# Moving the low-part split of each stage's entry weight panel from the Vector engine to GpSimd, with its own semaphore

A Trainium2 kernel in raw Bass, reviewed for correctness before it was run.

## The reference

~~~python
import jax, jax.numpy as jnp
from jax import lax
import numpy as np
D_MODEL = 2048
BATCH = 1
SEQ = 256
DEPTH = 2
PLE_DIM = 256
RET_WIDTH = D_MODEL // 2
RET_HEADS = 4
RET_HEAD_DIM = RET_WIDTH // RET_HEADS
RET_CHUNK = 128
RET_ROT_BASE = 10000.0
ATT_HEAD_DIM = 64
ATT_WIDTH = D_MODEL - RET_WIDTH
ATT_HEADS = ATT_WIDTH // ATT_HEAD_DIM
ATT_KV_HEADS = ATT_HEADS // 8
KV_WIDTH = ATT_KV_HEADS * ATT_HEAD_DIM
WINDOW = 128
ROPE_THETA = 10000.0
MIX_WIDTH = RET_WIDTH + ATT_WIDTH
SPLIT_SIZES = [RET_WIDTH, RET_WIDTH, RET_WIDTH, RET_WIDTH, ATT_WIDTH, KV_WIDTH, KV_WIDTH]
IN_WIDTH = sum(SPLIT_SIZES)
SPLIT_POINTS = np.cumsum(SPLIT_SIZES)[:-1].tolist()
D_FF = 5632
CONV_WIDTH = 3
LN_EPS = 1e-5
GN_EPS = 1e-6
DEEPNORM_ALPHA = (2 * DEPTH) ** 0.25
DEEPNORM_BETA = (8 * DEPTH) ** -0.25
kernel_name = "hybrid_retention_swa_sink_deepnorm"
F32 = jnp.float32
def layer_norm(x, g, b):
    xf = x.astype(F32)
    mu = xf.mean(-1, keepdims=True)
    var = jnp.square(xf - mu).mean(-1, keepdims=True)
    y = (xf - mu) * lax.rsqrt(var + LN_EPS) * g.astype(F32) + b.astype(F32)
    return y.astype(x.dtype)
def rotary(x, positions, inv_freq):
    ang = positions.astype(F32)[..., None] * inv_freq
    cos = jnp.cos(ang)[:, :, None, :]
    sin = jnp.sin(ang)[:, :, None, :]
    x1, x2 = jnp.split(x.astype(F32), 2, axis=-1)
    return jnp.concatenate([x1 * cos - x2 * sin, x1 * sin + x2 * cos], axis=-1).astype(x.dtype)
def retention_chunkwise(q, k, v):
    B, S, H, dk = q.shape
    dv = v.shape[-1]
    C = RET_CHUNK
    N = S // C
    log_g = jnp.log1p(-jnp.exp2(-5.0 - jnp.arange(H, dtype=F32)))
    q = q.astype(F32).reshape(B, N, C, H, dk)
    k = k.astype(F32).reshape(B, N, C, H, dk) * (dk ** -0.5)
    v = v.astype(F32).reshape(B, N, C, H, dv)
    idx = jnp.arange(C, dtype=F32)
    diff = idx[:, None] - idx[None, :]
    decay = jnp.where(diff[None] >= 0, jnp.exp(log_g[:, None, None] * jnp.maximum(diff, 0.0)[None]), 0.0)
    scores = jnp.einsum('bnihd,bnjhd->bnhij', q, k) * decay
    inner = jnp.einsum('bnhij,bnjhe->bnihe', scores, v)
    q_decay = jnp.exp(log_g[None, :] * (idx[:, None] + 1.0))
    k_decay = jnp.exp(log_g[None, :] * (C - 1.0 - idx[:, None]))
    chunk_decay = jnp.exp(log_g * C)
    def step(state, inp):
        qc, kc, vc = inp
        cross = jnp.einsum('bihd,bhde->bihe', qc, state) * q_decay[None, :, :, None]
        state = state * chunk_decay[None, :, None, None] + jnp.einsum(
            'bjhd,bjhe->bhde', kc * k_decay[None, :, :, None], vc)
        return state, cross
    init = jnp.zeros((B, H, dk, dv), F32)
    _, cross = lax.scan(step, init, (jnp.moveaxis(q, 1, 0), jnp.moveaxis(k, 1, 0), jnp.moveaxis(v, 1, 0)))
    cross = jnp.moveaxis(cross, 0, 1)
    return (inner + cross).reshape(B, S, H, dv)
def head_group_norm(y, g, b):
    mu = y.mean(-1, keepdims=True)
    var = jnp.square(y - mu).mean(-1, keepdims=True)
    y = (y - mu) * lax.rsqrt(var + GN_EPS)
    B, S, H, dv = y.shape
    return y.reshape(B, S, H * dv) * g.astype(F32) + b.astype(F32)
def sliding_window_attention_sinks(q, k, v, sinks):
    B, S, Hq, d = q.shape
    Hkv = k.shape[2]
    G = Hq // Hkv
    W = WINDOW
    N = S // W
    qb = q.astype(F32).reshape(B, N, W, Hkv, G, d)
    def band(t):
        t = t.astype(F32)
        prev = jnp.pad(t, ((0, 0), (W, 0), (0, 0), (0, 0)))[:, :S].reshape(B, N, W, Hkv, d)
        return jnp.concatenate([prev, t.reshape(B, N, W, Hkv, d)], axis=2)
    kb = band(k)
    vb = band(v)
    blk = jnp.arange(N)[:, None, None]
    qi = jnp.arange(W)[None, :, None]
    kj = jnp.arange(2 * W)[None, None, :]
    delta = qi + W - kj
    mask = (delta >= 0) & (delta < W) & (blk * W - W + kj >= 0)
    s = jnp.einsum('bnihgd,bnjhd->bnhgij', qb, kb) * (d ** -0.5)
    s = jnp.where(mask[None, :, None, None], s, -jnp.inf)
    sink = sinks.astype(F32).reshape(Hkv, G)[None, None, :, :, None, None]
    m = jnp.maximum(s.max(-1, keepdims=True), sink)
    pr = jnp.exp(s - m)
    pr = pr / (pr.sum(-1, keepdims=True) + jnp.exp(sink - m))
    o = jnp.einsum('bnhgij,bnjhd->bnihgd', pr, vb)
    return o.reshape(B, S, Hq * d)
def causal_depthwise_conv(h, w, b):
    S = h.shape[1]
    hp = jnp.pad(h, ((0, 0), (CONV_WIDTH - 1, 0), (0, 0)))
    out = b
    for kk in range(CONV_WIDTH):
        out = out + hp[:, kk:kk + S] * w[kk]
    return out
def setup_inputs(seed: int = 0) -> dict:
    key = jax.random.key(seed)
    ks = jax.random.split(key, 20)
    nrm = jax.random.normal
    beta = DEEPNORM_BETA
    x = nrm(ks[0], (BATCH, SEQ, D_MODEL), F32)
    p = nrm(ks[1], (DEPTH, BATCH, SEQ, PLE_DIM), F32)
    positions = jnp.broadcast_to(jnp.arange(SEQ, dtype=jnp.int32)[None, :], (BATCH, SEQ))
    col_scale = jnp.concatenate([
        jnp.ones((2 * RET_WIDTH,), F32), jnp.full((RET_WIDTH,), beta, F32), jnp.ones((RET_WIDTH,), F32),
        jnp.ones((ATT_WIDTH + KV_WIDTH,), F32), jnp.full((KV_WIDTH,), beta, F32)])
    w_in = nrm(ks[2], (DEPTH, D_MODEL, IN_WIDTH), F32) * (D_MODEL ** -0.5) * col_scale
    w_out = nrm(ks[3], (DEPTH, MIX_WIDTH, D_MODEL), F32) * (MIX_WIDTH ** -0.5) * beta
    ret_norm_g = 1.0 + 0.02 * nrm(ks[4], (DEPTH, RET_WIDTH), F32)
    ret_norm_b = 0.02 * nrm(ks[5], (DEPTH, RET_WIDTH), F32)
    attn_sinks = nrm(ks[6], (DEPTH, ATT_HEADS), F32)
    ln1_g = 1.0 + 0.02 * nrm(ks[7], (DEPTH, D_MODEL), F32)
    ln1_b = 0.02 * nrm(ks[8], (DEPTH, D_MODEL), F32)
    w_ffn_up = nrm(ks[9], (DEPTH, D_MODEL, 2 * D_FF), F32) * (D_MODEL ** -0.5) * beta
    ffn_conv_w = nrm(ks[10], (DEPTH, CONV_WIDTH, 2 * D_FF), F32) * (CONV_WIDTH ** -0.5)
    ffn_conv_b = 0.02 * nrm(ks[11], (DEPTH, 2 * D_FF), F32)
    w_ffn_down = nrm(ks[12], (DEPTH, D_FF, D_MODEL), F32) * (D_FF ** -0.5) * beta
    ln2_g = 1.0 + 0.02 * nrm(ks[13], (DEPTH, D_MODEL), F32)
    ln2_b = 0.02 * nrm(ks[14], (DEPTH, D_MODEL), F32)
    w_ple_gate = nrm(ks[15], (DEPTH, D_MODEL, D_MODEL), F32) * (D_MODEL ** -0.5)
    b_ple_gate = 0.01 * nrm(ks[16], (DEPTH, D_MODEL), F32)
    w_ple_proj = nrm(ks[17], (DEPTH, PLE_DIM, D_MODEL), F32) * (PLE_DIM ** -0.5) * beta
    return {"x": x, "p": p, "positions": positions, "w_in": w_in, "w_out": w_out,
            "ret_norm_g": ret_norm_g, "ret_norm_b": ret_norm_b, "attn_sinks": attn_sinks,
            "ln1_g": ln1_g, "ln1_b": ln1_b, "w_ffn_up": w_ffn_up, "ffn_conv_w": ffn_conv_w,
            "ffn_conv_b": ffn_conv_b, "w_ffn_down": w_ffn_down, "ln2_g": ln2_g, "ln2_b": ln2_b,
            "w_ple_gate": w_ple_gate, "b_ple_gate": b_ple_gate, "w_ple_proj": w_ple_proj}
def reference(x, p, positions, w_in, w_out, ret_norm_g, ret_norm_b, attn_sinks, ln1_g, ln1_b,
              w_ffn_up, ffn_conv_w, ffn_conv_b, w_ffn_down, ln2_g, ln2_b, w_ple_gate, b_ple_gate,
              w_ple_proj):
    B, S, _ = x.shape
    ret_inv_freq = 1.0 / (RET_ROT_BASE ** jnp.linspace(0.0, 1.0, RET_HEAD_DIM // 2, dtype=F32))
    att_inv_freq = ROPE_THETA ** (-jnp.arange(0, ATT_HEAD_DIM, 2, dtype=F32) / ATT_HEAD_DIM)
    for i in range(DEPTH):
        proj = x @ w_in[i]
        rq, rk, rv, rg, aq, ak, av = jnp.split(proj, SPLIT_POINTS, axis=-1)
        rq = rotary(rq.reshape(B, S, RET_HEADS, RET_HEAD_DIM), positions, ret_inv_freq)
        rk = rotary(rk.reshape(B, S, RET_HEADS, RET_HEAD_DIM), positions, ret_inv_freq)
        ret = retention_chunkwise(rq, rk, rv.reshape(B, S, RET_HEADS, RET_HEAD_DIM))
        ret = jax.nn.silu(rg.astype(F32)) * head_group_norm(ret, ret_norm_g[i], ret_norm_b[i])
        aq = rotary(aq.reshape(B, S, ATT_HEADS, ATT_HEAD_DIM), positions, att_inv_freq)
        ak = rotary(ak.reshape(B, S, ATT_KV_HEADS, ATT_HEAD_DIM), positions, att_inv_freq)
        att = sliding_window_attention_sinks(aq, ak, av.reshape(B, S, ATT_KV_HEADS, ATT_HEAD_DIM),
                                             attn_sinks[i])
        mix = jnp.concatenate([ret, att], axis=-1).astype(x.dtype) @ w_out[i]
        x = layer_norm(DEEPNORM_ALPHA * x + mix, ln1_g[i], ln1_b[i])
        h = causal_depthwise_conv(x @ w_ffn_up[i], ffn_conv_w[i], ffn_conv_b[i])
        gate, up = jnp.split(h, 2, axis=-1)
        ffn = (jax.nn.silu(gate) * up) @ w_ffn_down[i]
        ple = (p[i] @ w_ple_proj[i]) * jax.nn.sigmoid(x @ w_ple_gate[i] + b_ple_gate[i])
        x = layer_norm(DEEPNORM_ALPHA * x + ffn + ple, ln2_g[i], ln2_b[i])
    return x
_drawn_inputs = setup_inputs
def setup_inputs(seed=0):
    import zlib
    import numpy as np
    out = dict(_drawn_inputs(seed))
    spreads = {}
    factors = {'ret_norm_g': 8.0,
     'ret_norm_b': 8.0,
     'attn_sinks': 25.517,
     'ffn_conv_b': 8.0,
     'b_ple_gate': 40.822}
    for name, (base, spread) in spreads.items():
        noise = np.random.default_rng([zlib.crc32(name.encode()), seed]).standard_normal(out[name].shape)
        drawn = base * np.exp(spread * noise) if base else spread * noise
        out[name] = __import__('jax').numpy.asarray(drawn.astype(out[name].dtype))
    for name, factor in factors.items():
        out[name] = (out[name] * factor).astype(out[name].dtype)
    return out
~~~

## The kernel before

This version passed the check below.

Parts that the change does not touch are left out, as marked.

~~~python
from contextlib import ExitStack, contextmanager
import numpy as np
import concourse.bass as bass
from concourse import mybir
F32 = mybir.dt.float32
F32R = mybir.dt.float32r
I32 = mybir.dt.int32
ALU = mybir.AluOpType
ACT = mybir.ActivationFunctionType
AX_X = mybir.AxisListType.X
P = 128
D_MODEL, SEQ, DEPTH, PLE_DIM = 2048, 256, 2, 256
D_FF = 5632
M = SEQ // P
KD = D_MODEL // P
RET_HEADS, RET_DIM = 4, 256
RET_WIDTH = RET_HEADS * RET_DIM
ATT_HEADS, ATT_KV, ATT_DIM = 16, 2, 64
ATT_WIDTH = ATT_HEADS * ATT_DIM
RQ, RK, RV, RG, AQ = (n * RET_WIDTH for n in range(5))
AK = AQ + ATT_WIDTH
AV = AK + ATT_KV * ATT_DIM
IN_WIDTH = AV + ATT_KV * ATT_DIM
FREQS = RET_DIM // 2 + ATT_DIM // 2
ALPHA = float((2 * DEPTH) ** 0.25)
LN_EPS, GN_EPS = 1e-5, 1e-6
MASKED = -3.0e38
PANEL = 2048
SLOTS = 4
BANK = 512
FF_GROUP = 4
FF_GROUPS = D_FF // P // FF_GROUP
KFF = D_FF // P
HALF_PANELS = 4
KV_AT, KV_PANELS = HALF_PANELS, 2
OUT_PANELS = KD
PLE_PANELS = PLE_DIM // P
UP_BODY = 8
GATE_GROUPS = D_MODEL // BANK
GATE_PANELS = KD
# ... lines 41 to 44 left out
IN_HALVES = AK // 512
OUT_AT = made(IN_HALVES - 1)
GATE_AT = OUT_AT + OUT_PANELS
PLE_AT = GATE_AT + GATE_PANELS
UP_AT = PLE_AT + PLE_PANELS
DOWN_AT = UP_AT + FF_GROUPS * UP_BODY
PANELS = DOWN_AT + KFF
COPIES = M * (1 + IN_HALVES)
AQK_BANKS = 5
UNITS = M * ATT_KV * 2
TAPS = 2 * FF_GROUPS
BANKS_MADE = 2 * 7
PLE_MADE = 7
T_BANK = {(0, 0): 0, (0, 1): 1, (1, 0): 4, (1, 1): 5, (0, 2): 6, (1, 2): 7, (0, 3): 0, (1, 3): 1}
T_ORDER = list(T_BANK)
T_COUNT = 2 * len(T_ORDER)
FIRST_ORDER = [(m, q) for q in range(4) for m in range(M)]
Z_ON_VECTOR = [(1, 0), (0, 2), (0, 3)]
GATE_BANKS = (2, 4, 6, 0)
HALVES = [first + n for first in (AQ, RQ, RK, RG, RV) for n in (0, 512)]
MADE = [made(q) for q in range(IN_HALVES)]
STEPS = OUT_AT + 8
AQ_MADE, RQ_MADE, RK_MADE, RG_MADE, RV_MADE = MADE[1::2]
ANGLES = (3, 4, 5)
TABLES = 6
APPLY = (3, 4, 5, 6)
GATE_APPLY = (5, 6, 7, 9)
AQK_TRANSPOSE = {AQ_MADE + 2: (0, 1), AQ_MADE + 3: (2, 3), AQ_MADE + 4: (4,)}
AQK_PSUM = (4, 5, 6, 7, 6)
UNIT_START = AQ_MADE + 4
SCORES, MAXIMA, EXPONENTIALS, NORMALISE, TRANSPOSE_P, TAKE_P, ATTEND, TAKE_O = 0, 1, 2, 3, 3, 4, 4, 5
RQK_TRANSPOSE = {RG_MADE - 4: (0, 1), RG_MADE - 3: (4, 5), RG_MADE - 2: (2, 3), RG_MADE - 1: (6, 7)}
RET_SCORES = RG_MADE
SILU = RG_MADE + 1
RET_PV = (RG_MADE + 4, RV_MADE)
KEYS = 7
MULTIPLY = (8, AQ_MADE, 15, 19, 23, 27)
ADD = (9, AQ_MADE + 1, 17, 21, 25, 29)
RQK_ORDER = [n for pair in RQK_TRANSPOSE.values() for n in pair]
RET_PSUM = (2, 3, 6, 7)
# ... lines 85 to 104 left out
P_PSUM = 6
SCALE = 160
TWO_PI = 6283185307179586476925286766559005768394338798750 * 2 ** SCALE // 10 ** 48
PERIODS = 4096
# ... lines 109 to 116 left out
COARSE = angle_parts(TWO_PI * PERIODS, (8, 1, -6, -13, -20, -27, -34))
FINE = angle_parts(TWO_PI, (-9, -21, -33))
ROUND = 1.5 * 2.0 ** 23
def build(nc, a, out):
    with ExitStack() as ctx:
        def sb(name, shape, dt=F32):
            return ctx.enter_context(nc.sbuf_tensor(name, shape, dt))
        def sem(name):
            return ctx.enter_context(nc.semaphore(name))
# ... lines 126 to 129 left out
        pT_lo = sb("pT_lo", [P, PLE_PANELS, SEQ], F32R)
        w_hi = sb("w_hi", [P, SLOTS, PANEL], F32R)
        w_lo_at = nc.sbuf_base
        w_lo = sb("w_lo", [P, SLOTS, PANEL], F32R)
        raw = nc.alloc_sbuf_tensor_at("raw", [P, SLOTS, PANEL], F32, offset=w_lo_at)
        vec = sb("vec", [P, 2, D_MODEL])
        scratch = sb("scratch", [P, 6656])
# ... lines 137 to 143 left out
        small = sb("small", [P, 128])
        ln_cols = sb("ln_cols", [P, 4, DEPTH, KD])
        xT_hi, xT_lo = xT[:, :, 0, :], xT[:, :, 1, :]
        proj = work[:, 0:M * IN_WIDTH].rearrange("p (m c) -> p m c", m=M)
# ... lines 148 to 176 left out
        ln_moments = small[:, 96:100].rearrange("p (m s) -> p m s", m=M)
        rstd = small[:, 100:102]
        mean_off = small[:, 102:104]
        eps = small[:, 104:105]
        unused = small[:, 105:106]
        ret_moments = small[:, 0:16].rearrange("p (m h s) -> p m h s", m=M, h=RET_HEADS)
        ret_stats = small[:, 16:22]
        ret_rstd = small[:, 24:32].rearrange("p (m h) -> p m h", m=M)
        row_max = [small[:, 54 + 4 * u:58 + 4 * u] for u in range(2)]
        neg_max = [small[:, 62 + 4 * u:66 + 4 * u] for u in range(2)]
        sink_gap = [small[:, 70 + 4 * u:74 + 4 * u] for u in range(2)]
        row_sum = [small[:, 78 + 4 * u:82 + 4 * u] for u in range(2)]
        conv_group = small[:, 0:32].rearrange("p (k h c) -> p k h c", k=4, h=2)
        ps = ctx.enter_context(nc.psum_tensor("ps", [P, 8, BANK], F32))
        raw_arrived = [sem(f"raw_arrived{s}") for s in range(SLOTS)]
        hi_split = sem("hi_split")
        panels_split = sem("panels_split")
        panels_used = sem("panels_used")
        banks_made = sem("banks_made")
        x_loaded = {(m, q): sem(f"x_loaded{m}{q}") for m in range(M) for q in range(4)}
        first_arrived = [sem(f"first_arrived{c}") for c in range(4)]
        first_hi = sem("first_hi")
        first_lo = sem("first_lo")
        ident_loaded = sem("ident_loaded")
        consts_loaded = sem("consts_loaded")
        freq_loaded = sem("freq_loaded")
        p_loaded = sem("p_loaded")
        sinks_loaded = sem("sinks_loaded")
        ret_vec_loaded = sem("ret_vec_loaded")
        ln_vec_loaded = sem("ln_vec_loaded")
        ple_vec_loaded = sem("ple_vec_loaded")
        conv_loaded = sem("conv_loaded")
        stored = sem("stored")
        angles_reduced = sem("angles_reduced")
        tables_made = sem("tables_made")
        cols_loaded = sem("cols_loaded")
        cols_transposed = sem("cols_transposed")
# ... lines 214 to 289 left out
        def columns(l, norm):
            ln, row = (0, l) if norm else (1, l - 1)
            return ln_cols[:, 2 * ln, row, :], ln_cols[:, 2 * ln + 1, row, :]
        def stand_alone(eng):
            eng.sem_inc(waits_met, 1)
        block = ctx.enter_context(nc.Block())
        @block.sync
        def _(sp):
            def load(l, at, i, step, src, shape):
                s = at % SLOTS
                k, w = shape
                sp.wait_ge(panels_used, layered(l, PANELS, at + 1) + i * step)
                stand_alone(sp)
                sp.dma_start(raw[:, s, :].rearrange("p (k w) -> p k w", k=k),
                             src.rearrange("(k p) w -> p k w", p=P)).then_inc(raw_arrived[s], 16)
            def in_half(l, q):
# ... lines 306 to 316 left out
            def load_first():
                load_x(0, 0)
                for c in range(4):
                    sp.dma_start(raw[:, 0, c * 512:(c + 1) * 512],
                                 a["w_in"][0, c * P:(c + 1) * P, HALVES[0]:HALVES[0] + 512]).then_inc(first_arrived[c], 16)
                load_x(1, 0)
                load_x(0, 1)
            sp.dma_start(ident[:, :], a["c_ident"]).then_inc(ident_loaded, 16)
            load_first()
            for l in range(DEPTH):
                in_half(l, 0)
                for n in range(KV_PANELS):
# ... lines 329 to 331 left out
                for n in range(8):
                    row, col = RET_WIDTH + (n % 4) * 256, (n // 4) * 1024
                    load(l, OUT_AT + n, 0, 0, a["w_out"][l, row:row + 256, col:col + 1024], (2, 1024))
                for n in range(8, OUT_PANELS):
                    load(l, OUT_AT + n, 0, 0, a["w_out"][l, (n - 8) * P:(n - 7) * P, :], (1, D_MODEL))
                for n in range(GATE_PANELS):
                    row, col = (n % 4) * 512, (n // 4) * 512
                    load(l, GATE_AT + n, 0, 0, a["w_ple_gate"][l, row:row + 512, col:col + 512], (4, 512))
                for n in range(PLE_PANELS):
                    load(l, PLE_AT + n, 0, 0, a["w_ple_proj"][l, n * P:(n + 1) * P, :], (1, D_MODEL))
                with sp.Fori(0, FF_GROUPS) as i:
                    for j in range(UP_BODY):
                        load(l, UP_AT + j, i, UP_BODY,
                             a["w_ffn_up"][l, (j % 4) * 512:(j % 4 + 1) * 512,
                                           bass.ds(i * 512 + (j // 4) * D_FF, 512)], (4, 512))
                with sp.Fori(0, KFF // 4) as i:
                    for j in range(4):
                        load(l, DOWN_AT + j, i, 4, a["w_ffn_down"][l, bass.ds(i * 512 + j * P, P), :], (1, D_MODEL))
            for m in range(M):
                for half in range(2):
                    cols = slice(half * 1024, half * 1024 + 1024)
                    sp.wait_ge(out_ready, 2 * m + half + 1)
                    sp.dma_start(out[0, m * P:(m + 1) * P, cols], xt[:, m, cols]).then_inc(stored, 16)
            sp.wait_ge(stored, 16 * 2 * M)
        @block.gpsimd
        def _(pool):
            def everywhere(dst, row, signal):
                pool.dma_start(dst, row.to_broadcast([P, row.shape[1]])).then_inc(signal, 16)
            pool.dma_start(freq, a["c_freq"].to_broadcast([P, FREQS])).then_inc(freq_loaded, 16)
            for m in range(M):
                pool.dma_start(position[:, m:m + 1],
                               a["positions"][0, m * P:(m + 1) * P].rearrange("(p o) -> p o", o=1)).then_inc(freq_loaded, 16)
            for l in range(DEPTH):
                if l:
                    pool.wait_ge(sums_taken, 2 * l)
                else:
                    pool.wait_ge(raw_arrived[1], 16)
                stand_alone(pool)
                if l == 0:
                    pool.dma_start(band[:, :], a["c_band"]).then_inc(consts_loaded, 16)
                pool.dma_start(p_tok, a["p"][l, 0].rearrange("(m p) c -> p m c", p=P)).then_inc(p_loaded, 16)
                everywhere(sinks[:, :], a["attn_sinks"][l:l + 1, :], sinks_loaded)
                if l == 0:
                    for n, name in enumerate(("ln1_g", "ln1_b", "ln2_g", "ln2_b")):
                        for row in range(DEPTH):
                            first = (n * DEPTH + row) * KD
                            pool.dma_start(ln_rows[first:first + KD, :],
                                           a[name][row].rearrange("(k p) -> k p", p=P)).then_inc(cols_loaded, 16)
                if l:
                    pool.wait_ge(x_applied, 2 * l)
                else:
                    pool.wait_ge(panels_used, SLOTS + 8)
                stand_alone(pool)
                everywhere(vec[:, 0, 0:RET_WIDTH], a["ret_norm_g"][l:l + 1, :], ret_vec_loaded)
                everywhere(vec[:, 0, RET_WIDTH:], a["ret_norm_b"][l:l + 1, :], ret_vec_loaded)
                pool.dma_start(vec[:, 1, 1024:], a["c_decay"]).then_inc(ret_vec_loaded, 16)
                for gated_pair in ret_gated:
                    pool.wait_ge(gated_pair, l + 1)
                stand_alone(pool)
                everywhere(vec[:, 1, :], a["ln1_g"][l:l + 1, :], ln_vec_loaded)
                everywhere(vec[:, 0, :], a["ln1_b"][l:l + 1, :], ln_vec_loaded)
                for k in range(3):
                    pool.dma_start(conv_rows[0:2 * KFF, k, :],
                                   a["ffn_conv_w"][l, k].rearrange("(c f) -> c f", f=P)).then_inc(conv_loaded, 16)
                pool.dma_start(conv_rows[0:2 * KFF, 3, :],
                               a["ffn_conv_b"][l].rearrange("(c f) -> c f", f=P)).then_inc(conv_loaded, 16)
                pool.wait_ge(ret_transposed, layered(l, 4, 4))
                stand_alone(pool)
                everywhere(ple_bias, a["b_ple_gate"][l:l + 1, :], ple_vec_loaded)
                pool.wait_ge(x_applied, 2 * l + 1)
                stand_alone(pool)
                everywhere(vec[:, 1, :], a["ln2_g"][l:l + 1, :], ln_vec_loaded)
                everywhere(vec[:, 0, :], a["ln2_b"][l:l + 1, :], ln_vec_loaded)
        @block.scalar
        def _(act):
            link = Chain(act, act_step)
            def split(l, at, i=0, step=0):
                loads = layered(l, PANELS // SLOTS, at // SLOTS + (at % SLOTS != 0))
                act.wait_ge(raw_arrived[at % SLOTS], (loads + i * (step // SLOTS)) * 16)
                nc.scalar.copy(w_hi[:, at % SLOTS, :], raw[:, at % SLOTS, :]).then_inc(hi_split, 1)
            def used(l, n):
                return layered(l, PANELS, n + SLOTS)
            def take_z(l, norm, m, q):
                n = T_ORDER.index((m, q))
                gains, offsets = columns(l, norm)
                act.wait_ge(transposed, nth(l, norm, m, q))
                act.wait_ge(cols_made, 1)
                if n >= 2:
                    act.wait_ge(xT_lo_done, nth(l, norm, *T_ORDER[n - 2]))
                for c in range(4):
                    k = 4 * q + c
                    last = nc.scalar.activation(z[:, n % 2, c, :], transposed_part(m, q)[:, c, :], ACT.Identity,
# ... lines 424 to 443 left out
            def enter(l, norm, at):
# ... lines 445 to 465 left out
                take_hi(l, norm, 1, 3)
            act.sem_inc(proj_copied, 1)
            for l in range(DEPTH):
                def take_kv():
                    act.wait_ge(panels_used, used(l, KV_AT + KV_PANELS))
# ... lines 471 to 531 left out
                if l == 0:
                    take_hi(l, 0, 0, 0)
                    for c in range(4):
                        act.wait_ge(first_arrived[c], 16)
                        nc.scalar.copy(w_hi[:, 0, c * 512:(c + 1) * 512],
                                       raw[:, 0, c * 512:(c + 1) * 512]).then_inc(first_hi if c < 3 else hi_split, 1)
                    take_hi(l, 0, 1, 0)
                    take_hi(l, 0, 0, 1)
# ... lines 540 to 661 left out
                nc.scalar.activation(unused, ident[:, 0:1], ACT.Sqrt)
                if l < DEPTH - 1:
                    split(l + 1, 0)
                    split(l + 1, 1)
# ... lines 666 to 669 left out
        def _(dve):
            link = Chain(dve, dve_step)
            tt, ts, stt = nc.vector.tensor_tensor, nc.vector.tensor_scalar, nc.vector.scalar_tensor_tensor
            def used(l, n):
                return layered(l, PANELS, n + SLOTS)
            def split(l, at, i=0, step=0):
                dve.wait_ge(hi_split, layered(l, PANELS, at + 1) + i * step)
                tt(w_lo[:, at % SLOTS, :], raw[:, at % SLOTS, :],
                   w_hi[:, at % SLOTS, :].bitcast(F32), ALU.subtract).then_inc(panels_split, 1)
            def residual(l, stage, m, n, factor):
                b = 4 * m + n
                if b < 7:
                    dve.wait_ge(banks_made, layered(l, BANKS_MADE, 7 * stage + b + 1))
                else:
                    dve.wait_ge(panels_used, used(l, (GATE_AT, PANELS)[stage]))
                part = xt[:, m, n * BANK:(n + 1) * BANK]
                link(stt(part, part, factor, ps[:, b, :], ALU.mult, ALU.add))
# ... lines 687 to 700 left out
                    dve.wait_ge(xT_lo_done, nth(l, norm, *T_ORDER[n - 2]))
                dve.wait_ge(transposed, nth(l, norm, m, q))
                for c in range(4):
                    k = 4 * q + c
                    last = ts(z[:, n % 2, c, :], transposed_part(m, q)[:, c, :], gains[:, k:k + 1], offsets[:, k:k + 1],
                              ALU.mult, ALU.add)
                last.then_inc(z_made, 1)
            def take_lo(l, norm, m, q):
                dve.wait_ge(xT_hi_done, nth(l, norm, m, q))
                whole = transposed_part(m, q) if l == norm == 0 else z[:, T_ORDER.index((m, q)) % 2, :, :]
                tt(part_of_x(xT_lo, m, q), whole, part_of_x(xT_hi, m, q).bitcast(F32),
                   ALU.subtract).then_inc(xT_lo_done, 1)
            def take(l, norm, m, q):
                if (m, q) in Z_ON_VECTOR:
                    take_z(l, norm, m, q)
                take_lo(l, norm, m, q)
            def enter(l, norm, at, factor):
                before, stage = (l, 0) if norm else (l - 1, 1)
                for n in range(4):
                    residual(before, stage, 0, n, factor)
                statistics(before, stage, 0)
                for n in range(4):
                    residual(before, stage, 1, n, factor)
                take_lo(l, norm, 0, 0)
                statistics(before, stage, 1)
                dve.sem_inc(sums_taken, 1)
                take_lo(l, norm, 0, 1)
                take(l, norm, 1, 0)
                split(l, at + 1)
                take(l, norm, 1, 1)
                take(l, norm, 0, 2)
                split(l, at + 2)
                take(l, norm, 1, 2)
                take(l, norm, 0, 3)
                split(l, at + 3)
                take(l, norm, 1, 3)
            def apply(nth_norm, step):
# ... lines 738 to 740 left out
                if step == 3:
                    dve.sem_inc(x_applied, 1)
            dve.sem_inc(gate_summed, 1)
            dve.sem_inc(up_summed, 1)
            nc.vector.memset(eps, LN_EPS)
            def turns(dst, src, turn):
                link(ts(dst, src, 1.0 / turn, ROUND, ALU.mult, ALU.add))
                link(ts(dst, dst, ROUND, None, ALU.subtract))
            def less(k, part):
                link(stt(angle, k, -part, angle, ALU.mult, ALU.add))
# ... lines 751 to 772 left out
            for l in range(DEPTH):
                if l == 0:
                    take_lo(l, 0, 0, 0)
                    for c in range(4):
                        cols = slice(c * 512, (c + 1) * 512)
                        dve.wait_ge(*((first_hi, c + 1) if c < 3 else (hi_split, 1)))
                        tt(w_lo[:, 0, cols], raw[:, 0, cols], w_hi[:, 0, cols].bitcast(F32),
                           ALU.subtract).then_inc(first_lo if c < 3 else panels_split, 1)
                    take_lo(l, 0, 1, 0)
                    take_lo(l, 0, 0, 1)
# ... lines 783 to 792 left out
                def maxima(n):
# ... lines 794 to 806 left out
                    ts(neg_max[u], row_max[u], -1.0, None, ALU.mult)
                    tt(sink_gap[u], sink, row_max[u], ALU.subtract).then_inc(max_done, 1)
                def normalise(n):
                    u, keys = n % 2, P * (1 + n // 4)
# ... lines 811 to 871 left out
                def ret_normalise(pair):
# ... lines 873 to 875 left out
                    for m in range(M):
                        for h in (2 * pair, 2 * pair + 1):
                            y = ret_y[:, m, h * RET_DIM:(h + 1) * RET_DIM]
                            last = ts(y, y, ret_moments[:, m, h, 0:1], ret_rstd[:, m, h:h + 1], ALU.subtract, ALU.mult)
                    link(last)
                def take_ret_transposed(pair):
                    for b in (2 * pair, 2 * pair + 1):
                        dve.wait_ge(ret_hi, layered(l, 4, b + 1))
                        tt(xT_lo[:, 2 * b:2 * b + 2, :], chunks(RET_PSUM[b]),
                           xT_hi[:, 2 * b:2 * b + 2, :].bitcast(F32), ALU.subtract).then_inc(ret_lo, 1)
                def split_attention(j):
                    dve.wait_ge(att_hi, layered(l, 4, j + 1))
                    part = xT_hi[:, 8 + 2 * j:10 + 2 * j, :].rearrange("p c (m t) -> p c m t", m=M)
                    tt(xT_lo[:, 8 + 2 * j:10 + 2 * j, :].rearrange("p c (m t) -> p c m t", m=M),
                       attT[:, 2 * j:2 * j + 2, :, :], part.bitcast(F32), ALU.subtract).then_inc(att_lo, 1)
                def take_p():
                    dve.wait_ge(pT_hi_done, l + 1)
                    tt(pT_lo[:, :, :].rearrange("p k t -> p (k t)"), ps[:, P_PSUM, :],
                       pT_hi[:, :, :].rearrange("p k t -> p (k t)").bitcast(F32), ALU.subtract).then_inc(pT_lo_done, 1)
                dve.wait_ge(consts_loaded, 16)
                dve.wait_ge(sinks_loaded, layered(l, 16, 16))
                for s in range(3, STEPS):
# ... lines 898 to 910 left out
                    for q in range(6):
                        if s == MULTIPLY[q]:
                            rotate_half(q)[0]()
                        if s == ADD[q]:
                            rotate_half(q)[1]()
                            if q:
                                dve.sem_inc(att_rotated if q == 1 else ret_rotated, 1)
                    if (n := unit(s, NORMALISE)) is not None:
                        normalise(n)
# ... lines 920 to 924 left out
                        dve.wait_ge(ret_sigmoid, layered(l, 1, 1))
                        g = proj[:, :, RG:AQ]
                        link(tt(g, g, ret_sig, ALU.mult))
                    if s == SILU + 2:
                        ret_gain(ret_sig, vec[:, 0, RET_WIDTH:])
                    if s == SILU + 3:
                        ret_gain(proj[:, :, RG:AQ], vec[:, 0, 0:RET_WIDTH])
                    for pair in range(2):
                        if s == RET_PV[pair] + 1:
                            ret_statistics(pair)
                        if s == RET_PV[pair] + 2:
                            ret_normalise(pair)
                            ret_gate(pair)
                    if s in (RV_MADE - 1, RV_MADE):
                        for j in (2 * (s - RV_MADE + 1), 2 * (s - RV_MADE + 1) + 1):
                            split_attention(j)
                    if s == RV_MADE + 2:
                        take_ret_transposed(0)
                for n in range(8, OUT_PANELS):
                    split(l, OUT_AT + n + 1)
                enter(l, 1, GATE_AT, ALPHA)
                def take_gate(g):
                    dve.wait_ge(panels_used, used(l, GATE_AT + 4 * g + 4))
                    dve.wait_ge(ple_vec_loaded, layered(l, 16, 16))
                    cols = slice(g * BANK, (g + 1) * BANK)
                    for m in range(M):
                        tt(gate_sums[:, m, cols], ps[:, GATE_BANKS[g] + m, :], ple_bias[:, cols],
                           ALU.add).then_inc(gate_taken, 1)
                for n in range(3, GATE_PANELS):
                    split(l, GATE_AT + n + 1)
                    if n % 4 == 0:
                        take_gate(n // 4 - 1)
                    if n in GATE_APPLY:
                        apply(2 * l + 1, GATE_APPLY.index(n))
                split(l, PLE_AT + 1)
                take_gate(GATE_GROUPS - 1)
                def set_taps(half, i):
                    link(nc.vector.tensor_copy(conv_group[:, :, half, :],
                                               conv[:, :, bass.ds(i * FF_GROUP + half * KFF, FF_GROUP)]))
                    dve.sem_inc(conv_group_set, 1)
                def convolve(half, p, i, taps=True):
                    group = work[:, bass.ds(i * (FF_GROUP * SEQ), FF_GROUP * SEQ)]
                    if p == 0:
                        for c in (0, 2):
                            dve.wait_ge(x_lo_copied, layered(l, 4 * FF_GROUPS, 2 * half + c // 2 + 1) + i * 4)
                            stand_alone(dve)
                            link(tt(summed[:, c:c + 2, :], ps[:, 4 - 4 * half + c:6 - 4 * half + c, 0:SEQ],
                                    x_lo_part[:, c:c + 2, :], ALU.add))
                        dve.sem_inc((gate_summed, up_summed)[half], 1)
                    elif p < 3:
                        dve.wait_ge(conv_begun, layered(l, 4 * FF_GROUPS, 2 * half + p) + i * 4)
# ... lines 976 to 984 left out
                        if p == 2 and half == 0:
                            dve.sem_inc(gate_conv, 1)
                    else:
                        if taps:
                            set_taps(1 - half, i + half)
                        if half == 0:
                            dve.wait_ge(gate_sigmoid, layered(l, FF_GROUPS, 1) + i)
                            stand_alone(dve)
                        link(tt(group, group, tmp[half], ALU.mult))
                dve.wait_ge(conv_copied, layered(l, 1, 1))
                set_taps(0, 0)
                def times_gate(m, half):
# ... lines 997 to 1003 left out
                    link(tt(gate, ps[:, 4 * m + 2 * half:4 * m + 2 * half + 2, :], gate, ALU.mult))
                    dve.sem_inc(ple_taken, 1)
                def finish_ple(m):
                    stt(xt[:, m, :], xt[:, m, :], ALPHA, gate_sums[:, m, :], ALU.mult, ALU.add)
# ... lines 1008 to 1017 left out
                split(l, UP_AT + 4)
                stand_alone(dve)
                with link.loop(FF_GROUPS - 1, UP_LINKS) as i:
                    for j in range(UP_BODY):
                        split(l, UP_AT + 4 + j + 1, i, UP_BODY)
                        convolve(j // 4, j % 4, i)
                def down_step(j, i):
                    split(l, DOWN_AT + j, i, 4)
                    dve.wait_ge(g_hi, layered(l, KFF, j + 1) + i * 4)
                    tt(xT_lo[:, j % 4, :], work[:, bass.ds(i * (4 * SEQ) + j * SEQ, SEQ)],
                       xT_hi[:, j % 4, :].bitcast(F32), ALU.subtract).then_inc(g_split, 1)
                for j in range(4):
                    if j < 3:
                        split(l, DOWN_AT - 4 + j + 1)
                    else:
                        down_step(0, 0)
                    convolve(0, j, FF_GROUPS - 1)
                for j in range(4):
                    if j == 0:
                        convolve(1, 0, FF_GROUPS - 1)
                    down_step(j + 1, 0)
                    if j:
                        convolve(1, j, FF_GROUPS - 1, taps=False)
                stand_alone(dve)
                with dve.Fori(1, KFF // 4 - 1) as i:
                    for j in range(4):
                        down_step(j + 1, i)
                for j in range(3):
                    down_step(j + 1, KFF // 4 - 1)
                if l < DEPTH - 1:
                    split(l + 1, 0)
            def finish(m, half):
                x = xt[:, m, half * 1024:half * 1024 + 1024]
                dve.wait_ge(ln_vec_loaded, 32 * 2 * DEPTH)
                link(stt(x, x, ln_moments[:, m, 0:1], vec[:, 1, half * 1024:half * 1024 + 1024], ALU.subtract, ALU.mult))
                stt(x, x, rstd[:, m:m + 1], vec[:, 0, half * 1024:half * 1024 + 1024], ALU.mult,
                    ALU.add).then_inc(out_ready, 1)
            l = DEPTH - 1
            for n in range(4):
                residual(l, 1, 0, n, 1.0)
            statistics(l, 1, 0)
            finish(0, 0)
            residual(l, 1, 1, 0, 1.0)
            residual(l, 1, 1, 1, 1.0)
            finish(0, 1)
            residual(l, 1, 1, 2, 1.0)
            residual(l, 1, 1, 3, 1.0)
            statistics(l, 1, 1)
            finish(1, 0)
            finish(1, 1)
        @block.tensor
        def _(pe):
            mm = nc.tensor.matmul
            def columns_by_tokens(l, at, i, first_bank, first_chunk, first, last):
                s = at % SLOTS
                def weights(k, c):
                    return slice(k * 512 + c * P, k * 512 + (c + 1) * P)
                def high(k):
                    x = xT[:, first_chunk + k, :, :].rearrange("p s t -> p (s t)")
                    for c in range(FF_GROUP):
                        done = mm(ps[:, first_bank + c, :], w_hi[:, s, weights(k, c)], x, start=first and k == 0,
                                  stop=last and k == 3)
                    return done
                def low(k):
                    for c in range(FF_GROUP):
                        done = mm(ps[:, first_bank + c, 0:SEQ], w_lo[:, s, weights(k, c)], xT_hi[:, first_chunk + k, :],
                                  start=False, stop=False, skip_group_check=True)
                    return done
                pe.wait_ge(hi_split, layered(l, PANELS, at + 1) + i * UP_BODY)
                for k in range(4 - last):
                    high(k)
                pe.wait_ge(panels_split, layered(l, PANELS, at + 1) + i * UP_BODY)
                for k in range(4):
                    done = low(k)
# ... lines 1092 to 1094 left out
            def panel(l, at, i, step, products, show=None, ends=True):
                pe.wait_ge(panels_split, layered(l, PANELS, at + 1) + i * step)
                for at_product, (bank, hi, lo, x_hi, x_lo, first, last, wait) in enumerate(products):
                    if wait:
# ... lines 1099 to 1106 left out
            def tokens_by_columns(s, k_chunks, width, x_slots, banks, first, last, xh=xT_hi, xl=xT_lo,
# ... lines 1108 to 1110 left out
                for k in range(k_chunks):
                    for m, n in order:
                        lo, hi = k * width + n * BANK, k * width + min(width, (n + 1) * BANK)
                        x = (slice(None), x_slots[k], slice(m * P, (m + 1) * P))
                        found.append((banks(m, n)[:, 0:hi - lo], w_hi[:, s, lo:hi], w_lo[:, s, lo:hi], xh[x], xl[x],
                                      first and k == 0, last and k == k_chunks - 1, waits.get((m, n))))
                return found
# ... lines 1118 to 1124 left out
                for c in range(4):
                    k = 4 * q + c
                    last = transpose(ps[:, T_BANK[m, q], c * P:(c + 1) * P], xt[:, m, k * P:(k + 1) * P])
                last.then_inc(transposed, 1)
            def square(l, at, j, m, kind, first=False, last=False, waits=()):
                s = (at + j) % SLOTS
                x, w = {"hi hi": (xT_hi, w_hi), "lo hi": (xT_lo, w_hi), "hi lo": (xT_hi, w_lo)}[kind]
                for c in range(4):
                    if waits:
                        pe.wait_ge(*waits[c])
                    done = mm(ps[:, 2 + m, :], x[:, 4 * j + c, m * P:(m + 1) * P], w[:, s, c * 512:(c + 1) * 512],
                              start=first and c == 0, stop=last and c == 3)
                return done
            def enter(l, norm, at):
                def go(j, m):
                    pe.wait_ge(hi_split, layered(l, PANELS, at + j + 1))
                    pe.wait_ge(xT_hi_done, nth(l, norm, m, j))
                    if j == 0:
                        pe.wait_ge(panels_split, layered(l, PANELS, at + 1))
                        square(l, at, 0, m, "hi lo", first=True)
                    square(l, at, j, m, "hi hi")
                    pe.wait_ge(xT_lo_done, nth(l, norm, m, j))
                    done = square(l, at, j, m, "lo hi")
                    if j == 0 and m == 1:
                        done.then_inc(panels_used, 1)
                def low(j):
                    pe.wait_ge(panels_split, layered(l, PANELS, at + j + 1))
                    square(l, at, j, 0, "hi lo", last=j == 3)
                    square(l, at, j, 1, "hi lo", last=j == 3).then_inc(panels_used, 1)
                def over(*parts):
                    for m, q in parts:
                        transpose_x(l, norm, m, q)
                if l == norm == 0:
                    over((0, 0))
                    pe.wait_ge(xT_hi_done, 1)
                    square(l, at, 0, 0, "hi hi", first=True, waits=[(first_hi, c + 1) for c in range(3)] + [(hi_split, 1)])
                    over((1, 0))
                    pe.wait_ge(xT_lo_done, 1)
                    square(l, at, 0, 0, "lo hi")
                    over((0, 1))
                    square(l, at, 0, 0, "hi lo", waits=[(first_lo, c + 1) for c in range(3)] + [(panels_split, 1)])
                    go(0, 1)
                    over((1, 1), (0, 2))
# ... lines 1168 to 1189 left out
            def wide(l, at, slot, first, last, i=0, step=0, xh=xT_hi, xl=xT_lo, order=None, waits={}, show=None, ends=True):
                panel(l, at, i, step,
                      tokens_by_columns(at % SLOTS, 1, D_MODEL, [slot], lambda m, n: ps[:, 4 * m + n, :],
                                        first, last, xh, xl, order, waits), show, ends)
            pe.sem_inc(panels_used, SLOTS)
            pe.wait_ge(ident_loaded, 16)
            for n in range(6):
                transpose(ps[:, 3, 0:P], ident[:, :])
            for l in range(DEPTH):
                if l == 0:
                    enter(l, 0, 0)
# ... lines 1201 to 1205 left out
                if l == 0:
                    pe.wait_ge(cols_loaded, 16 * 4 * DEPTH)
                    transpose(ps[:, 7, 0:P], ln_rows).then_inc(cols_transposed, 1)
                def transpose_aqk(n):
# ... lines 1210 to 1397 left out
UP_LINKS = 2 * (2 + 2 * 2 + 1 + 1)
# ... lines 1399 to 1414 left out
def kernel(**inputs):
# ... lines 1416 to 1419 left out
    for name, value in [*inputs.items(), *constants().items()]:
        value = np.ascontiguousarray(value)
        arrays[f"in_{name}"] = value
        aps[name] = nc.dram_tensor(f"in_{name}", value.shape, mybir.dt.from_np(value.dtype), kind="ExternalInput").ap()
    out = nc.dram_tensor("out_x", (1, SEQ, D_MODEL), F32, kind="ExternalOutput").ap()
# ... lines 1425 to 1428 left out
~~~

## The change

At the entry of each later projection stage the Vector engine is busy with residual sums and layer-norm statistics. The change takes the subtraction that makes the low half of that stage's first weight panel off its queue. GpSimd, otherwise only issuing DMAs, runs `split_entry` once the high half is ready and signals `entry_split`, on which TensorE waits before its first "hi lo" product. The Vector engine adds one to `panels_split` in `enter`, so the running panel numbering holds for all other panels.

~~~diff
--- before.py
+++ after.py
@@ -191,8 +191,9 @@
         raw_arrived = [sem(f"raw_arrived{s}") for s in range(SLOTS)]
         hi_split = sem("hi_split")
         panels_split = sem("panels_split")
         panels_used = sem("panels_used")
+        entry_split = sem("entry_split")
         banks_made = sem("banks_made")
         x_loaded = {(m, q): sem(f"x_loaded{m}{q}") for m in range(M) for q in range(4)}
         first_arrived = [sem(f"first_arrived{c}") for c in range(4)]
         first_hi = sem("first_hi")
@@ -356,8 +357,13 @@
         @block.gpsimd
         def _(pool):
             def everywhere(dst, row, signal):
                 pool.dma_start(dst, row.to_broadcast([P, row.shape[1]])).then_inc(signal, 16)
+            def split_entry(l, at):
+                pool.wait_ge(hi_split, layered(l, PANELS, at + 1))
+                stand_alone(pool)
+                nc.gpsimd.tensor_tensor(w_lo[:, at % SLOTS, :], raw[:, at % SLOTS, :],
+                                        w_hi[:, at % SLOTS, :].bitcast(F32), ALU.subtract).then_inc(entry_split, 1)
             pool.dma_start(freq, a["c_freq"].to_broadcast([P, FREQS])).then_inc(freq_loaded, 16)
             for m in range(M):
                 pool.dma_start(position[:, m:m + 1],
                                a["positions"][0, m * P:(m + 1) * P].rearrange("(p o) -> p o", o=1)).then_inc(freq_loaded, 16)
@@ -397,12 +403,15 @@
                                a["ffn_conv_b"][l].rearrange("(c f) -> c f", f=P)).then_inc(conv_loaded, 16)
                 pool.wait_ge(ret_transposed, layered(l, 4, 4))
                 stand_alone(pool)
                 everywhere(ple_bias, a["b_ple_gate"][l:l + 1, :], ple_vec_loaded)
+                split_entry(l, GATE_AT)
                 pool.wait_ge(x_applied, 2 * l + 1)
                 stand_alone(pool)
                 everywhere(vec[:, 1, :], a["ln2_g"][l:l + 1, :], ln_vec_loaded)
                 everywhere(vec[:, 0, :], a["ln2_b"][l:l + 1, :], ln_vec_loaded)
+                if l < DEPTH - 1:
+                    split_entry(l + 1, 0)
         @block.scalar
         def _(act):
             link = Chain(act, act_step)
             def split(l, at, i=0, step=0):
@@ -715,8 +724,9 @@
                     take_z(l, norm, m, q)
                 take_lo(l, norm, m, q)
             def enter(l, norm, at, factor):
                 before, stage = (l, 0) if norm else (l - 1, 1)
+                dve.sem_inc(panels_split, 1)
                 for n in range(4):
                     residual(before, stage, 0, n, factor)
                 statistics(before, stage, 0)
                 for n in range(4):
@@ -939,9 +949,9 @@
                         for j in (2 * (s - RV_MADE + 1), 2 * (s - RV_MADE + 1) + 1):
                             split_attention(j)
                     if s == RV_MADE + 2:
                         take_ret_transposed(0)
-                for n in range(8, OUT_PANELS):
+                for n in range(8, OUT_PANELS - 1):
                     split(l, OUT_AT + n + 1)
                 enter(l, 1, GATE_AT, ALPHA)
                 def take_gate(g):
                     dve.wait_ge(panels_used, used(l, GATE_AT + 4 * g + 4))
@@ -1043,10 +1053,8 @@
                     for j in range(4):
                         down_step(j + 1, i)
                 for j in range(3):
                     down_step(j + 1, KFF // 4 - 1)
-                if l < DEPTH - 1:
-                    split(l + 1, 0)
             def finish(m, half):
                 x = xt[:, m, half * 1024:half * 1024 + 1024]
                 dve.wait_ge(ln_vec_loaded, 32 * 2 * DEPTH)
                 link(stt(x, x, ln_moments[:, m, 0:1], vec[:, 1, half * 1024:half * 1024 + 1024], ALU.subtract, ALU.mult))
@@ -1139,9 +1147,9 @@
                 def go(j, m):
                     pe.wait_ge(hi_split, layered(l, PANELS, at + j + 1))
                     pe.wait_ge(xT_hi_done, nth(l, norm, m, j))
                     if j == 0:
-                        pe.wait_ge(panels_split, layered(l, PANELS, at + 1))
+                        pe.wait_ge(*((entry_split, 2 * l + norm) if l + norm else (panels_split, 1)))
                         square(l, at, 0, m, "hi lo", first=True)
                     square(l, at, j, m, "hi hi")
                     pe.wait_ge(xT_lo_done, nth(l, norm, m, j))
                     done = square(l, at, j, m, "lo hi")
~~~

## The check

The check is the build for the chip, then a run in the instruction-level simulator with its race detector on. The run must end, and the outputs must be finite and agree with the reference within bounds. The ways it can end:

A. it passes
B. a data race: two accesses to the same memory (SBUF, PSUM or DRAM) that nothing orders, a PSUM bank conflict among them
C. a semaphore race: a wait that different increments can meet, or an increment or clear that is not ordered with a wait and can change what the wait sees
D. deadlock or hang: instructions wait on each other for ever, whether the build finds the cycle, the simulator stops, or the run times out
E. NaN or inf turns up in an output or on the way
F. wrong values: finite, but they differ from the reference by more than the check allows
G. a read of memory that was never written or still holds another tile's data, or an access out of bounds
H. the build refuses the kernel: no space, an operand or instruction that the hardware rules do not allow, or a check of the builder such as low-precision accumulation
I. the chip stops the program with an error

## The review, before the run

**Buffer moved to GpSimd.** `raw` and `w_lo` share addresses, so the subtraction is in place, as it was on Vector. GpSimd waits on `hi_split` for `at + 1`. ScalarE makes that increment after waiting on `raw_arrived`, so the load, the high copy and the subtraction are ordered. TensorE's `go` waits on `entry_split` before `square(l, at, 0, m, "hi lo", first=True)`. Its later `panels_used` increment releases the slot to the next load. Safe.

**`entry_split` counts.** GpSimd increments for the layer 0 gate panel, layer 1 panel 0 and the layer 1 gate panel: 1, 2, 3. The waits use `2 * l + norm`: (0,1) is 1, (1,0) is 2, (1,1) is 3. The case (0,0) keeps `panels_split >= 1`, which Vector's chunked first split still supplies. Safe.

**`panels_split` totals.** `split(l, GATE_AT)` is removed for both layers, and `split(l + 1, 0)` once. `enter` runs three times on Vector, each adding one. Totals agree.

**Deadlock.** GpSimd blocks on `hi_split` for the gate panel, which needs a load and ScalarE but no later GpSimd work. The `x_applied` wait comes after the split that TensorE needs. The next-layer split precedes the `sums_taken >= 2` wait, which `enter(1, 0)` satisfies. No cycle seen.

**Lost transitive ordering.** Vector no longer waits for the entry panel's `hi_split` before `enter`. Its residuals wait on `banks_made` or `panels_used`, and `take_lo` on `xT_hi_done`. The entry split that the old TensorE wait counted preceded the residuals in Vector's program, so that wait did not protect the PSUM banks.

**Engine rules and numerics.** All operands are in SBUF, with the same shapes, bitcast and `F32R` output as before. GpSimd is slower, but that affects only time. A refusal of the dtype on this engine is unlikely.

**The least trusted place: `dve.sem_inc(panels_split, 1)`.** Until now the visible `panels_split` increments were attached to the subtraction through `.then_inc(panels_split, 1)`, so each meant that a panel's low half had landed. The new increment is a bare semaphore instruction. The Trainium skill, "PSUM — Partial Sum Buffer", says such instructions run on the sequencer, which waits only for earlier engine work to be dispatched. They are not completion signals.

The instruction just before it is the last output-panel split, `split(l, OUT_AT + 15)`, and this is not wrapped in `link`. Two other visible relay increments, `ple_taken` and `conv_group_set`, directly follow a `link(...)`, which appears to wait for completion.

In layer 0 numbers, after `OUT_AT + 14` is split the count is `OUT_AT + 15`. TensorE's product for output panel 15 waits in `panel` for `OUT_AT + 16`. Two increments can supply it: completion of split 15, or the bare increment. If the bare one lands first, TensorE may read `w_lo` slot `(OUT_AT + 15) % 4` while Vector is still overwriting raw weights there.

The later TensorE wait on `entry_split` does not help, because it protects a different panel. The residual waits do not help either, because they come after the bare increment in Vector's program.

The same pattern occurs at the layer boundary. The last down panel is split in `down_step(3, 10)`, a `g_split` subtraction follows, then `enter(1, 0)` increments. The down-panel wait for `PANELS` can again be met by the wrong increment. The visible code shows no link between them.

A detector that treats a sequencer increment as unordered with an in-flight engine completion reports an ambiguous wait on `panels_split`. Reporting the underlying `w_lo` access instead would be a data race. If the simulator retires semaphore instructions after earlier Vector work, the version passes.

A 0.29, B 0.16, C 0.46, D 0.03, E 0.01, F 0.02, G 0.01, H 0.02, I 0.00

Forecast: C

## The result

The version failed with a semaphore race.

~~~text
SemaphoreRace: DVE (I-2778) increments semaphore 105:panels_split from 58 to 59 and is not ordered after PE (I-6326)'s wait for it >= 55, which can be met by DVE (I-2771) (incremented it to 55) and also by this update: on hardware the wait may pass after either.
~~~

## The repair

A later version passed the same check. Against the failing version:

~~~diff
--- before.py
+++ after.py
@@ -719,18 +719,19 @@
                 whole = transposed_part(m, q) if l == norm == 0 else z[:, T_ORDER.index((m, q)) % 2, :, :]
                 tt(part_of_x(xT_lo, m, q), whole, part_of_x(xT_hi, m, q).bitcast(F32),
                    ALU.subtract).then_inc(xT_lo_done, 1)
             def take(l, norm, m, q):
                 if (m, q) in Z_ON_VECTOR:
                     take_z(l, norm, m, q)
                 take_lo(l, norm, m, q)
             def enter(l, norm, at, factor):
                 before, stage = (l, 0) if norm else (l - 1, 1)
+                dve.wait_ge(panels_split, layered(l, PANELS, at))
                 dve.sem_inc(panels_split, 1)
                 for n in range(4):
                     residual(before, stage, 0, n, factor)
                 statistics(before, stage, 0)
                 for n in range(4):
                     residual(before, stage, 1, n, factor)
                 take_lo(l, norm, 0, 0)
                 statistics(before, stage, 1)
                 dve.sem_inc(sums_taken, 1)
~~~

## Why

**The fault.** The new first action of Vector's `enter`, `dve.sem_inc(panels_split, 1)`, is a bare semaphore instruction. The other `panels_split` increments shown are attached to a subtraction by `.then_inc` and fire when that subtraction completes. Vector runs its instructions in order, so the old increments rose in panel order, and a count of n meant that n low halves had landed. The bare increment has no such tie to the subtractions ahead of it.

**The numbers.** `AK` is 5120, so `IN_HALVES` is 10, and the input takes 10 × 4 + 2 = 42 panels. The definition of `made` is left out, but with `OUT_AT` = 42 and 16 output panels, `GATE_AT` is 58. That agrees with "from 58 to 59": the reported update is the bare increment of `enter(0, 1, GATE_AT, ALPHA)`, standing in for gate panel 58.

The instruction numbers agree as well. The loop `for n in range(8, OUT_PANELS - 1):` splits panels 51 to 57, with one wait and one subtraction per trip. If I-2771 is the subtraction of panel 54 (n = 11), those of panels 55, 56 and 57 are I-2773, I-2775 and I-2777. The bare increment is then I-2778, as reported. The wait for 55 belongs to panel 54, that is `OUT_AT + 12`, since `panel` waits for `at + 1`.

**Why 55 and not 58.** `load` waits for `panels_used` to reach `at + 1`, and TensorE gives `SLOTS` = 4 credits at the start. Panel 57 therefore loads only after panels 0 to 53 have been used. Vector's wait on `hi_split` for panel 57 orders the bare increment after those, so the wait for 54 is settled.

Nothing orders it after the subtractions of panels 54 to 57. With 54 increments landed, the bare one could be the 55th, and TensorE could pass before panel 54 is split. The waits for 56, 57 and 58 have the same weakness; the tool named the lowest.

**The repair.** One line is added: `dve.wait_ge(panels_split, layered(l, PANELS, at))`, directly before the bare increment. For the reported call it waits for 58, a value only the 58 attached increments can supply. The bare increment can then only make 59, and no wait for 58 or less can owe its passing to it. This cures the order of events and does not merely silence the check. TensorE may still be behind when the 59th increment lands, but the data it waits for is already there.

The line stands inside `enter`, so it covers every call. Assuming `layered(l, n, k)` is `l * n + k`, with `PANELS` = 208, the layer-1 calls wait for 208 and 266. The rest of the repair diff is context. `split_entry` and `entry_split` are unchanged in the version that passed, so moving the subtraction to GpSimd was not the fault.

**Not settled.** The failing run names one pair only. Whether the two later calls would have been reported is not run. `layered` and TensorE's call for the wide output panels are left out, so the panel behind I-6326 is read from its wait value. No run shows wrong data being read.

## On a chip

It could do harm: by the Trainium skill, "PSUM — Partial Sum Buffer", a semaphore instruction runs on the sequencer, which waits only for earlier engine work to be dispatched, so the increment can land while a subtraction is still queued or running. By the code `raw` and `w_lo` share their bytes, so a TensorE that passed early could multiply by unsplit weights as the low part and give finite wrong sums. No chip run is shown, and harm depends on TensorE reaching its wait, and the data behind it, before the outstanding subtraction has landed.

## The review in hindsight

The forecast was right. The deciding step was to ask what the replacement increment certifies: "The new increment is a bare semaphore instruction." The review set this against the attached `.then_inc(panels_split, 1)` and noted that the preceding `split(l, OUT_AT + 15)` was "not wrapped in `link`".

One real flaw is the reach of the race. For the layer 0 call the review worked only the wait for `OUT_AT + 16`, which is 58, and treated every earlier subtraction as landed: "after `OUT_AT + 14` is split the count is `OUT_AT + 15`". The tool named the wait for 55, three panels earlier.

The visible `sp.wait_ge(panels_used, layered(l, PANELS, at + 1) + i * step)` together with `pe.sem_inc(panels_used, SLOTS)` shows that only panels up to 53 are certain to be settled when panel 57 can be split. Four subtractions may be outstanding, so four waits were exposed. The letter does not change. The layer-boundary case it also raised was not reported by the failing run, but it falls under the same repaired line.

## What to carry to other kernels

When an increment attached to an engine instruction is replaced by a bare one to keep a count aligned, equal totals are not enough. Check that every earlier increment of that semaphore has landed before the bare one can be issued, because a wait at or below the count that is not yet settled may otherwise be met by the wrong increment. Work out how many producers can be outstanding from the slot count, and test all of those waits. A wait by the issuing engine on the same semaphore's prior value, just before the bare increment, restored the order here.
